# A change to a kernel

A Trainium2 kernel in raw Bass. Each change is traced through the code before it is run; then its result is given, and at the end why.

## The inputs

From the reference program:

~~~python
D_MODEL = 1024
BATCH = 1
SEQ = 512
DEPTH = 1
CHUNK = 64
MIX_WIDTH = D_MODEL
POOL_WIDTH = D_MODEL // 2
POOL_GROUPS = 4
POOL_GROUP_DIM = POOL_WIDTH // POOL_GROUPS
POOL_WINDOWS = (2, 4, 8, 16)
GDN_WIDTH = MIX_WIDTH - POOL_WIDTH
GDN_HEADS = 4
GDN_HEAD_DIM = GDN_WIDTH // GDN_HEADS
CONV_WIDTH = 4
D_FF = 4 * D_MODEL
EPS = 1e-6
IN_WIDTH = POOL_WIDTH + 4 * GDN_WIDTH + 2 * GDN_HEADS
DEPTH_2 = 2
N_MIXERS = 2
NEG_INF = -1e30
FORCE_SCORE = 1e9
N_HEADS = 16
HEAD_DIM = 64
N_KV_GROUPS = 4
HEADS_PER_GROUP = N_HEADS // N_KV_GROUPS
ATTN_WIDTH = N_HEADS * HEAD_DIM
KV_WIDTH = N_KV_GROUPS * HEAD_DIM
CMP_BLOCK = 32
CMP_STRIDE = 16
CMP_HIDDEN = 256
SEL_BLOCK = 64
SEL_TOPK = 16
WINDOW = 512
Q_BLOCK = 64
NSA_IN = ATTN_WIDTH + 6 * KV_WIDTH + 3 * N_HEADS + ATTN_WIDTH
SSM_WIDTH = D_MODEL
SSM_GROUP = 16
SSM_GROUPS = SSM_WIDTH // SSM_GROUP
SSM_STATE = 64
SCAN_CHUNK = 128
DT_MIN = 1e-3
DT_MAX = 1e-1
_drawn_inputs = setup_inputs
def setup_inputs(seed=0):
    out = dict(first_inputs(seed))
    for name, value in second_inputs(seed + 1).items():
        if name != "x":
            out[name + "_2"] = value
    return out
def setup_inputs(seed=0):
    import zlib
    import numpy as np
    out = dict(_drawn_inputs(seed))
    spreads = {}
    factors = {'norm_mix': 3.092,
     'gdn_norm': 7.112,
     'norm_mlp': 3.416,
     'l0_norm_2': 7.109,
     'l0_cmp_k_pe_2': 8.0,
     'l0_cmp_v_pe_2': 34.094,
     'l1_norm_2': 27.38,
     'l1_log_dt_2': 83.176,
     'l1_lambda_re_2': 200.0,
     'l1_lambda_im_2': 70.744,
     'l1_b_re_2': 139.92,
     'l1_b_im_2': 133.24,
     'l1_c_re_2': 130.688,
     'l1_c_im_2': 111.784,
     'final_norm_2': 23.804}
    for name, (base, spread) in spreads.items():
        noise = np.random.default_rng([zlib.crc32(name.encode()), seed]).standard_normal(out[name].shape)
        drawn = base * np.exp(spread * noise) if base else spread * noise
        out[name] = __import__('jax').numpy.asarray(drawn.astype(out[name].dtype))
    for name, factor in factors.items():
        out[name] = (out[name] * factor).astype(out[name].dtype)
    return out
~~~

## The kernel

This version passes the check below. Parts that the changes do not touch are left out, as marked.

~~~python
import numpy as np
import concourse.bass as bass
from concourse import mybir
from contextlib import ExitStack
STOP = 99
D = 1024
T = 512
KT = D // 128
TT = T // 128
EPS = 1e-6
NEG = -1e30
NHG = 4
CH = 64
NCH = T // CH
FT = 4 * D // 128
PAD = 16
PW = T + PAD
CONV = 4
NH = 16
NG = 4
DH = 64
CMPB, CMPS = 32, 16
NCMP = (T - CMPB) // CMPS + 1
SG = 64
SC = 16
SP = 64
FR = 8
NC8 = T // FR
NPAIR = SG // 2
SLOTS = dict(inp=20, out=8, up0=16, down0=16, up1=16, down1=16, nsa=16, val=4, zed=8, nout=8, sin=16, glu=16, sout=8)
TILES = dict(inp=20, out=8, up0=16, down0=8, up1=16, down1=8, nsa=16, val=4, zed=8, nout=8, sin=16, glu=16, sout=8)
def bases(counts):
    at, out = 0, {}
    for name, n in counts.items():
        out[name] = at
        at += n
    return out, at
SLOT0, NSLOT = bases(SLOTS)
TILE0, NTILE = bases(TILES)
_mid = round((2 * np.pi - 6.28125) * 2.0 ** 21) / 2.0 ** 21
TWO_PI = [6.28125, _mid, 2 * np.pi - 6.28125 - _mid]
PI32 = float(np.nextafter(np.float32(np.pi), np.float32(0)))
ROUND = 1.5 * 2.0 ** 23
CONST_W = dict(ident=128, ones=128, cumsum=128, block=128, half=256, maskneg=128, neg16=128,
               low32=128, low64=128, dist=512, cdist=TT * NCMP, cmask=TT * NCMP, slope=NH,
               invcount=4 * PAD)
CONST_AT, NCONST = bases(CONST_W)
PARAM_W = dict(norm_mix=8, norm_mlp=8, norm_final=8, l0_norm=8, l1_norm=8, final_norm=8,
               conv=12 * CONV, pool_scale=4, gdn_norm=1, a_log=16, dt_bias=16, kpe=CMPB // 2, vpe=CMPB // 2,
               d_skip=8, log_dt=NPAIR, lre=NPAIR, lim=NPAIR)
PARAM_AT, NPARAM = bases(PARAM_W)
def build(nc, A, scratch, out_dram):
    f32 = mybir.dt.float32
    ALU = mybir.AluOpType
    ACT = mybir.ActivationFunctionType
    AX = mybir.AxisListType
    i32 = mybir.dt.int32
    ctx = ExitStack()
    with ctx:
        def sb(name, shape):
            return ctx.enter_context(nc.sbuf_tensor(name, shape, f32))
        def sem(name):
            return ctx.enter_context(nc.semaphore(name))
        f32r = mybir.dt.float32r
        plan = [nc.sbuf_base + -nc.sbuf_base % 64]
        def place(name, shape, dtype=f32, over=None, at=0):
            size = 4 * int(np.prod(shape[1:]))
            if over is None:
                start = plan[0]
                plan[0] += size + -size % 64
            else:
                start = PLACE[over] + at
            PLACE[name] = start
            return nc.alloc_sbuf_tensor_at(name, shape, dtype, offset=start)
        PLACE = {}
        KB = 1024
        hT = place("hT", [128, KT, T])
        uT = place("uT", [128, KT, T])
        mixT = place("mixT", [128, KT, T])
        uH = place("uH", [128, KT, T], f32r, over="uT")
        uL = place("uL", [128, KT, T], f32r, over="mixT")
        RING_FF = 4
        RING = 4
# ... lines 84 to 87 left out
        bigB = place("bigB", [128, 16384])
        ffH = place("ffH", [128, FT // 2, T], f32r, over="bigA")
        ffL = place("ffL", [128, FT // 2, T], f32r, over="bigA", at=32 * KB)
        mH = place("mH", [128, KT, T], f32r, over="bigB")
        mL = place("mL", [128, KT, T], f32r, over="bigB", at=32 * KB)
# ... lines 93 to 99 left out
        ps = ctx.enter_context(nc.psum_tensor("ps", [128, 8, 512], f32))
        def const(name):
            a = CONST_AT[name]
            return consts[:, a:a + CONST_W[name]]
        def param(name):
            a = PARAM_AT[name]
            return params[:, a:a + PARAM_W[name]]
        def view(t, at, *dims):
            n = int(np.prod(dims))
            v = t[:, at:at + n]
            if len(dims) == 2:
                return v.rearrange("p (a b) -> p a b", b=dims[1])
            if len(dims) == 3:
                return v.rearrange("p (a b c) -> p a b c", b=dims[1], c=dims[2])
            return v
        uflat = uT[:, :, :].rearrange("p a b -> p (a b)")
        ident, ones = const("ident"), const("ones")
        projT = view(bigA, 0, 20, PW)
        qkvT = view(bigA, 20 * PW, 12, T)
        GA = TT * NHG * 128
# ... lines 120 to 124 left out
        A4T, Rr = urr
        kcT, val, AT, A8, Yy, Bm32, Bm64, aS = kbe, vb, Xx, Aa, A2, A2T, A4, A2
        gB = Mm
        abS = small[:, 0:32].rearrange("p (t c) -> p t c", c=8)
        w_ab = small[:, 32:96]
        gx, ga, ge, gl, gg, bta, gc, eg, ekd, beg = (small[:, 96 + 16 * i:112 + 16 * i] for i in range(10))
        nalog = small[:, 256:272]
        egl = small[:, 272:304]
        Sst = view(mixT[:, :, :].rearrange("p a b -> p (a b)"), 4 * T, 2, 512)
        vnew = mixT[:, 6, :]
        l2n = mixT[:, 4:6, :]
        sq_qk = view(bigB, 12288, 8, T)
        gdnO = view(uflat, 0, NHG, T)
        w_pool = view(bigB, 0, 4, 128)
        ptmp = [bigB[:, 1024:1024 + PW], bigB[:, 2048:2048 + PW]]
        pooled = view(bigB, 4096, 4, T)
        eps_ap, one_ap, zero_ap = small[:, 304:305], small[:, 305:306], small[:, 307:308]
# ... lines 142 to 163 left out
        UNITS = [(t, half, qt) for t in range(KT) for half in range(2) for qt in range(TT)]
# ... lines 165 to 173 left out
        BWT = [view(bigB, 4096 * i, NPAIR, 128) for i in range(2)]
# ... lines 175 to 181 left out
        CA = [view(uflat, 0, NPAIR, 128), view(mixT[:, :, :].rearrange("p a b -> p (a b)"), 0, NPAIR, 128)]
# ... lines 183 to 224 left out
        tile_evicted = sem("tile_evicted")
        rms_sq, rms_sum, rms_std, rms_out = sem("rms_squares"), sem("rms_sum"), sem("rms_std"), sem("rms_out")
# ... lines 227 to 229 left out
        ab_ready, ab_copied = sem("ab_ready"), sem("ab_copied")
        pooled_done, pool_mm, pool_out = sem("pooled"), sem("pool_product"), sem("pool_out")
        conv_step, conv_silu = sem("conv_step"), sem("conv_silu")
        l2_sq, l2_sum, l2_std, l2_out = sem("l2_squares"), sem("l2_sum"), sem("l2_std"), sem("l2_out")
        gate_a, gate_b = sem("gate_scalar_engine"), sem("gate_vector_engine")
        gate_mm = sem("gate_cumsum")
        row_mm, row_dec, row_exp, dec_exp = sem("row_sums"), sem("row_masked"), sem("row_exp"), sem("decay_ready")
# ... lines 237 to 242 left out
        m_lead, m_split = sem("mixed_lead"), sem("mixed_split")
        out_done = sem("out_written")
        LIM = {1: 40, 2: 40, 3: 40, 4: 184, 5: 256}.get(STOP, 2 * NSLOT)
        block = ctx.enter_context(nc.Block())
        ROUNDS = ["attn", "attnT", "ktok", "vtok", "gram", "AT", "A2", "A2T", "R2", "A4", "A4T", "R4",
                  "A8", "R8", "X32", "Y32", "R32", "X64", "Y64", "R64", "val", "kcT"]
        def hd(x, tt, h):
            return x[:, tt, h * 128:(h + 1) * 128]
        @block.sync
        def _(sp):
            for j in range(RING):
                sp.dma_start(raw[:, j, :], A["wstream"][j]).then_inc(half_loaded[j], 16)
            with sp.Fori(1, LIM // RING) as m:
                for j in range(RING):
                    sp.wait_ge(half_split, m * RING + j - RING + 1)
                    sp.dma_start(raw[:, j, :], A["wstream"][m * RING + j]).then_inc(half_loaded[j], 16)
            if STOP < 99:
                for q in (s_wab, s_wpool, s_param, s_const):
                    sp.wait_ge(q, 16)
        @block.tensor
        def _(pe):
            u_parts = (uH, uL)
            def rms_pe(n):
                for k in range(KT):
                    pe.wait_ge(rms_sq, n * KT + k + 1)
                    i = pe.matmul(ps[:, 4, :], ones, uT[:, k, :], start=k == 0, stop=k == KT - 1)
                i.then_inc(rms_sum, 1)
            def product(out, left, right, first, last):
                (lh, ll), (rh, rl) = left, right
                pe.matmul(out, lh, rh, start=first, stop=False)
                pe.matmul(out, lh, rl, start=False, stop=False)
                return pe.matmul(out, ll, rh, start=False, stop=last)
            def half_slot(out, n, j, right, first, last, ready=None):
                pe.wait_ge(half_split, n + 1)
                for k in range(4):
                    if ready is not None:
                        pe.wait_ge(ready[0], ready[1] + k + 1)
                    i = product(out, (wh[:, j, k * 128:(k + 1) * 128], wl[:, j, k * 128:(k + 1) * 128]),
                                right(k), first and k == 0, last and k == 3)
                i.then_inc(half_used, 1)
            def tile_group(name, m, x, first=False, ready=None):
                for t in range(4):
                    if not first:
                        pe.wait_ge(tile_evicted, m * 4 + TILE0[name] + t - 3)
                    for h in range(2):
                        half_slot(ps[:, t, :], m * 8 + 2 * SLOT0[name] + 2 * t + h, (2 * t + h) % RING,
                                  lambda k: (x[0][:, h * 4 + k, :], x[1][:, h * 4 + k, :]), h == 0, h == 1,
                                  (ready[0], ready[1] + 4 * h) if ready is not None and t == 0 else None)
            def linear(name, x=(uH, uL), first=False, ready=None):
                tile_group(name, 0, x, first=first, ready=ready)
                with pe.Fori(1, TILES[name] // 4) as m:
                    tile_group(name, m, x)
            pe.wait_ge(s_const, 16)
            rms_pe(0)
            linear("inp", first=True, ready=(rms_out, 0))
            if STOP <= 1:
                return
            pe.wait_ge(wab_split, 2)
            for tt in range(TT):
                for k in range(KT):
                    tok = slice(tt * 128, (tt + 1) * 128)
                    i = product(ps[:, 5, tt * 8:(tt + 1) * 8], (uH[:, k, tok], uL[:, k, tok]),
                                (wabH[:, k * 8:(k + 1) * 8], wabL[:, k * 8:(k + 1) * 8]), k == 0, k == KT - 1)
            i.then_inc(ab_ready, 1)
            pe.wait_ge(s_wpool, 16)
            for g in range(4):
                pe.wait_ge(pooled_done, g + 1)
                pe.wait_ge(tile_evicted, TILES["inp"])
                pe.matmul(ps[:, g, :], w_pool[:, g, :], pooled[:, g, :], start=True, stop=True).then_inc(pool_mm, 1)
            for i in range(8):
                pe.wait_ge(l2_sq, i + 1)
                if i < 1:
                    pe.wait_ge(ab_copied, 1)
                if i >= 2:
                    pe.wait_ge(l2_std, i - 1)
                pe.matmul(ps[:, 4 + i % 2, :], ones, sq_qk[:, i, :], start=True, stop=True).then_inc(l2_sum, 1)
            pe.wait_ge(gate_b, 2)
            pe.wait_ge(pool_out, 4)
            pe.matmul(ps[:, 0, 0:16], const("cumsum"), gg, start=True, stop=True)
            pe.matmul(ps[:, 0, 16:32], const("block"), gg, start=True, stop=True)
            for c in range(2):
                i = pe.matmul(ps[:, 0, 32 + 16 * c:48 + 16 * c], const("half")[:, 128 * c:128 * c + 128], gg,
                              start=True, stop=True)
            i.then_inc(gate_mm, 1)
            for tt in range(TT):
                if tt == 0:
                    pe.wait_ge(gate_b, 3)
                    pe.wait_ge(l2_std, 8)
                for h in range(NHG):
                    i = pe.matmul(ps[:, 4 + tt, h * 128:(h + 1) * 128], hd(gB, tt, h), const("cumsum"),
                                  start=True, stop=True)
                i.then_inc(row_mm, 1)
            if STOP <= 2:
                return
            def qk(i, tt, h):
                return qkvT[:, i * 4 + h, tt * 128:(tt + 1) * 128]
            def operands(name, tt, h):
# ... lines 340 to 361 left out
                    "kcT": lambda: (hd(kbe, tt, h), hd(Rr, tt, h)),
                }[name]()
            pe.wait_ge(l2_out, 8)
            pe.wait_ge(dec_exp, TT)
            pe.wait_ge(row_exp, TT)
            for r, name in enumerate(ROUNDS):
                for tt in range(TT):
# ... lines 369 to 382 left out
            for c in range(NCH):
                tt, half = c // 2, c % 2
                P = slice(64 * half, 64 * half + 64)
                S = Sst[:, c % 2, :]
# ... lines 387 to 468 left out
            for tt in range(TT):
                if tt >= 2:
                    pe.wait_ge(cs_x, tt - 1)
                for t in range(KT):
                    for half in range(2):
                        P = slice(64 * half, 64 * half + 64)
# ... lines 475 to 487 left out
            def scores(u):
                t, half, qt = UNITS[u]
                P = slice(64 * half, 64 * half + 64)
                W = (qt + 1) * 128
                if u >= 2:
                    pe.wait_ge(at_s, u - 1)
                for b in range(2):
                    i = pe.matmul(ps[:, u % 2 * 2 + b, 0:W], nsT[P, t, qt * 128:(qt + 1) * 128],
                                  nsT[P, 12 + 2 * b + t // 4, 0:W], start=True, stop=True)
                i.then_inc(at_qk, 1)
            def turn(u):
                t, half, qt = UNITS[u]
                pe.wait_ge(at_p, u + 1)
                if u >= 1:
                    pe.wait_ge(at_ev, u)
                for b in range(2):
                    for kt in range(qt + 1):
                        i = pe.transpose(ps[:, 4 + b, kt * 128:(kt + 1) * 128], prob[:, u % 3, b, kt * 128:(kt + 1) * 128], ident)
                i.then_inc(at_t, 1)
# ... lines 507 to 554 left out
            def lag_kernel(m):
                if m >= 2:
                    pe.wait_ge(k_ev, m - 1)
                for q in range(4):
                    for half in range(2):
                        pair = m * 4 + q
                        P = slice(64 * half, 64 * half + 64)
# ... lines 562 to 569 left out
            def chunk_outputs(m):
                if m >= 2:
                    pe.wait_ge(y_ev, m - 1)
                for q in range(8):
                    for half in range(2):
                        pair = m * 8 + q
                        g = 2 * pair + half
                        P = slice(64 * half, 64 * half + 64)
# ... lines 578 to 605 left out
        def _(act):
            count = [0]
            def own(i):
                count[0] += 1
                i.then_inc(acc_, 1)
                act.wait_ge(acc_, count[0])
# ... lines 612 to 614 left out
            act.dma_start(w_ab, A["w_ab"]).then_inc(s_wab, 16)
            act.dma_start(bigB[:, 0:512], A["w_pool"]).then_inc(s_wpool, 16)
            def rms_act(n):
                for k in range(KT):
                    act.activation(uT[:, k, :], hT[:, k, :], ACT.Square).then_inc(rms_sq, 1)
                act.wait_ge(rms_sum, n + 1)
                act.activation(rms[:, :], ps[:, 4, :], ACT.Sqrt, scale=1.0 / D, bias=eps_ap).then_inc(rms_std, 1)
            full = [0]
            def lead(dst):
                n = full[0]
                full[0] += 1
                act.wait_ge(x_full, n + 1)
                act.activation(dst, xs[:, n % 2, :], ACT.Copy).then_inc(x_lead, 1)
            act.wait_ge(s_x, 16)
            act.wait_ge(pads0, 3)
            rms_act(0)
            for k in range(KT):
                lead(uH[:, k, :])
            def evict(name, lo, hi, f):
                with act.Fori(lo // 4, hi // 4) as m:
                    for j in range(4):
                        act.wait_ge(half_used, m * 8 + 2 * SLOT0[name] + 2 * j + 2)
                        f(m * 4 + j, ps[:, j, :]).then_inc(tile_evicted, 1)
            def silu_convolved(lo):
                with act.Fori(lo, lo + 4) as n:
                    act.wait_ge(conv_step, n * 4 + 4)
                    act.activation(qkvT[:, n, :], qkvT[:, n, :], ACT.Silu).then_inc(conv_silu, 1)
                    if lo < 8:
                        act.wait_ge(conv_silu, n + 1)
                        act.activation(sq_qk[:, n, :], qkvT[:, n, :], ACT.Square).then_inc(l2_sq, 1)
            evict("inp", 0, 12, lambda n, p: act.activation(projT[:, n, PAD:PW], p, ACT.Copy))
            silu_convolved(0)
            evict("inp", 12, 16, lambda n, p: act.activation(projT[:, n, PAD:PW], p, ACT.Copy))
            silu_convolved(4)
            evict("inp", 16, 20, lambda n, p: act.activation(projT[:, n, PAD:PW], p, ACT.Silu))
            silu_convolved(8)
            for g in range(4):
                act.wait_ge(pool_mm, g + 1)
                act.activation(mixT[:, g, :], ps[:, g, :], ACT.Copy, scale=param("pool_scale")[:, g:g + 1]).then_inc(pool_out, 1)
            for i in range(8):
                act.wait_ge(l2_sum, i + 1)
                if i >= 2:
                    act.wait_ge(l2_out, i - 1)
                act.activation(l2n[:, i % 2, :], ps[:, 4 + i % 2, :], ACT.Sqrt, bias=eps_ap).then_inc(l2_std, 1)
            act.wait_ge(gate_b, 1)
            own(act.activation(ge, ga, ACT.Exp, scale=-1.0))
            act.activation(gl, ge, ACT.Ln, bias=one_ap).then_inc(gate_a, 1)
            act.activation(nalog, param("a_log"), ACT.Exp).then_inc(gate_a, 1)
            act.activation(bta.rearrange("p (t h) -> p t h", h=4), abS[:, :, 4:8], ACT.Sigmoid).then_inc(gate_a, 1)
            act.wait_ge(gate_b, 4)
            act.activation(eg, ps[:, 0, 0:16], ACT.Exp).then_inc(gate_a, 1)
            act.activation(egl, ps[:, 0, 32:64], ACT.Exp).then_inc(gate_a, 1)
            act.activation(ekd, gl, ACT.Exp).then_inc(gate_a, 1)
            for tt in range(TT):
                act.wait_ge(row_dec, tt + 1)
                for h in range(NHG):
                    i = act.activation(hd(dec, tt, h), hd(dec, tt, h), ACT.Exp, bias=gc[:, tt * 4 + h:tt * 4 + h + 1])
                i.then_inc(dec_exp, 1)
            for tt in range(TT):
                act.wait_ge(row_mm, tt + 1)
                act.activation(A4T[:, tt, :], ps[:, 4 + tt, :], ACT.Exp).then_inc(row_exp, 1)
            act.wait_ge(rnd_ev, 4 * (ROUNDS.index("gram") + 1))
            act.wait_ge(pool_out, 4)
            for g in range(4):
                act.activation(mH[:, g, :], mixT[:, g, :], ACT.Copy).then_inc(m_lead, 1)
            if STOP <= 3:
                return
            for c in range(NCH):
                act.wait_ge(sc_o, c + 1)
                src = ps[:, 5 + 2 * (c % 2), 0:NHG * CH].rearrange("p (h c) -> p h c", c=CH)
                act.activation(gdnO[:, :, c * CH:(c + 1) * CH], src, ACT.Copy).then_inc(sc_oe, 1)
            act.wait_ge(sc_oe, NCH)
            sq = urr[1].rearrange("p a b -> p (a b)")
            for h in range(NHG):
                act.activation(sq[:, h * T:(h + 1) * T], gdnO[:, h, :], ACT.Square).then_inc(go_sq, 1)
            for h in range(NHG):
                act.wait_ge(go_sum, h + 1)
                act.activation(qkvT[:, h, :], ps[:, 4 + h, :], ACT.Sqrt, scale=1.0 / 128, bias=eps_ap).then_inc(go_std, 1)
            for h in range(NHG):
                lead(mH[:, 4 + h, :])
            act.wait_ge(tile_evicted, TILE0["out"] + 8)
            rms_act(1)
            for x, n in enumerate("kv"):
# ... lines 698 to 702 left out
            for part in range(2):
                name = f"up{part}"
                if part:
                    act.wait_ge(tile_evicted, TILE0[name])
                with act.Fori(0, FT // 8) as m:
                    for j in range(4):
                        act.wait_ge(half_used, m * 8 + 2 * SLOT0[name] + 2 * j + 2)
                        act.activation(relu[:, j, :], ps[:, j, :], ACT.Relu).then_inc(tile_evicted, 1)
                        act.wait_ge(tile_evicted, m * 4 + TILE0[name] + j + 1)
                        act.wait_ge(ff_room, m * 4 + part * FT // 2 + j + 1)
                        act.activation(squared[:, j, :], relu[:, j, :], ACT.Square).then_inc(ff_sq, 1)
# ... lines 714 to 750 left out
            for n in range(len(UNITS) + 2):
                if n < len(UNITS):
                    t, half, qt = UNITS[n]
                    W = (qt + 1) * 128
# ... lines 755 to 759 left out
                if n >= 2:
                    u = n - 2
                    W = (UNITS[u][2] + 1) * 128
# ... lines 763 to 784 left out
            def store_b(c):
                for ri in range(2):
                    for q in range(2):
                        act.wait_ge(bt_mm, c * 4 + ri * 2 + q + 1)
                        act.activation(BWT[ri].rearrange("p g c -> p (g c)")[:, (c * 8 + q * 4) * 128:(c * 8 + q * 4 + 4) * 128],
                                       ps[:, 4 + q, :], ACT.Copy).then_inc(bt_ev, 1)
# ... lines 791 to 810 left out
            def store_kernel(m):
                act.wait_ge(k_mm, m + 1)
                n = m % 4
                act.activation(Kl[:, n * 8:n * 8 + 8, :].rearrange("p (q h) c -> p h q c", h=2),
                               ps[0:SC, m % 2 * 2:m % 2 * 2 + 2, :].rearrange("p h (q c) -> p h q c", c=128),
                               ACT.Copy).then_inc(k_ev, 1)
            def fill_lags(part):
                act.wait_ge(k_ev, (part + 1) * 4)
                for j in range(FR):
                    act.dma_start(Tm[112 - 16 * j:128 - 16 * j, :, 16 * j:128], Kl[:, :, 0:128 - 16 * j]).then_inc(t_in, 16)
            def store_y(part):
                for m in range(2 * part, 2 * part + 2):
                    act.wait_ge(y_mm, m + 1)
                    act.activation(uc[:, m * 16:m * 16 + 16, :].rearrange("p (q h) c -> p h q c", h=2),
                                   ps[:, 4 + m % 2 * 2:6 + m % 2 * 2, :].rearrange("p h (q c) -> p h q c", c=NC8),
                                   ACT.Copy).then_inc(y_ev, 1)
                act.wait_ge(y_ev, 2 * part + 2)
                act.dma_start(scratch["y"][part], uc[:, part * 32:part * 32 + 32, :]).then_inc(y_stored, 16)
            def load_y(part):
                act.wait_ge(y_stored, 16 * part + 16)
                by_group = scratch["y"][part].rearrange("(j c) (t g) n -> g c t j n", c=SC, g=8)
                for g in range(8):
                    for t in range(4):
                        act.dma_start(yF[16 * g:16 * g + 16, 4 * part + t, :].rearrange("p (j n) -> p j n", n=NC8),
                                      by_group[g, :, t]).then_inc(y_in, 16)
            def gelu(part):
                for k in range(4 * part, 4 * part + 4):
                    act.wait_ge(y_d, k + 1)
                    act.activation(yD[:, k, :], yD[:, k, :], ACT.Gelu_apprx_tanh).then_inc(y_act, 1)
                    act.wait_ge(y_act, k + 1)
                    act.activation(uH[:, k, :], yD[:, k, :], ACT.Copy).then_inc(y_lead, 1)
# ... lines 842 to 857 left out
            with act.Fori(0, 4) as m:
                for x in range(2):
                    act.wait_ge(half_used, m * 8 + 2 * SLOT0["glu"] + 4 * x + 4)
                    act.wait_ge(tile_evicted, m * 4 + TILE0["glu"] + 2 * x - 2)
                    act.activation(sg[:, x, :], ps[:, 2 * x + 1, :], ACT.Sigmoid).then_inc(glu_s, 1)
                for x in range(2):
                    act.wait_ge(glu_m, m * 2 + x + 1)
                    act.activation(mH[:, m * 2 + x, :], gprod[:, x, :], ACT.Copy).then_inc(glu_lead, 1)
            act.wait_ge(tile_evicted, NTILE)
            rms_act(5)
            act.wait_ge(rms_out, 6 * KT)
            act.dma_start(out_dram, hT[:, :, :]).then_inc(out_done, 16)
            act.wait_ge(out_done, 16)
        @block.gpsimd
        def _(pool):
            def split_weights(lo, hi):
                hi = min(hi, LIM)
                if hi <= lo:
                    return
                with pool.Fori(lo // RING, hi // RING) as m:
                    for j in range(RING):
                        pool.wait_ge(half_loaded[j], m * 16 + 16)
                        if lo:
                            pool.wait_ge(half_used, m * RING + j - RING + 1)
                        pool.tensor_tensor(wh[:, j, :], raw[:, j, :], zero_ap.to_broadcast([128, 512]), ALU.add).then_inc(half_lead, 1)
                        pool.wait_ge(half_lead, m * RING + j + 1)
                        pool.tensor_tensor(wl[:, j, :], raw[:, j, :], wh[:, j, :].bitcast(f32), ALU.subtract).then_inc(half_split, 1)
            pool.memset(projT[:, :, 0:PAD], 0.0).then_inc(pads0, 1)
            pool.memset(eps_ap, EPS).then_inc(pads0, 1)
            pool.memset(one_ap, 1.0).then_inc(pads0, 1)
            pool.memset(zero_ap, 0.0).then_inc(pads0, 1)
            pool.wait_ge(pads0, 4)
            def split_small(loaded, done, w, parts):
                pool.wait_ge(loaded, 16)
                pool.tensor_copy(parts[0][:, :], w).then_inc(done, 1)
                pool.wait_ge(done, 1)
                pool.tensor_tensor(parts[1][:, :], w, parts[0][:, :].bitcast(f32), ALU.subtract).then_inc(done, 1)
            split_weights(0, RING)
            split_weights(RING, 2 * 12)
            split_small(s_wab, wab_split, w_ab, (wabH, wabL))
            split_weights(2 * 12, 2 * SLOT0["out"] + RING)
            for g in range(4):
                pool.wait_ge(m_lead, g + 1)
                if g == 0:
                    pool.wait_ge(rnd_ev, 4 * (ROUNDS.index("A8") + 1))
                pool.tensor_tensor(mL[:, g, :], mixT[:, g, :], mH[:, g, :].bitcast(f32), ALU.subtract).then_inc(m_split, 1)
            split_weights(2 * SLOT0["out"] + RING, 2 * SLOT0["nsa"])
            split_small(s_wgate, wgate_split, w_gate, (wgH, wgL))
            split_weights(2 * SLOT0["nsa"], 2 * SLOT0["nout"] + RING)
# ... lines 907 to 916 left out
            pool.wait_ge(tables, 1)
            pool.wait_ge(half_used, 2 * SLOT0["glu"])
            for c in range(4):
                gs = slice(16 + c * 4, 20 + c * 4)
# ... lines 921 to 935 left out
        def _(dve):
            count = [0]
            def own(i):
                count[0] += 1
                i.then_inc(dvc, 1)
                dve.wait_ge(dvc, count[0])
            full, split = [0], [0]
            def rest(dst, leading):
                n = split[0]
                split[0] += 1
                dve.wait_ge(x_lead, n + 1)
                return dve.tensor_tensor(dst, xs[:, n % 2, :], leading.bitcast(f32), ALU.subtract)
            def rms_dve(n, weight, dst):
                dve.wait_ge(rms_std, n + 1)
                own(dve.reciprocal(rms[:, :], rms[:, :]))
                for k in range(KT + 1):
                    if k < KT:
# ... lines 953 to 959 left out
                        else:
                            dve.scalar_tensor_tensor(dst[:, k, :], hT[:, k, :], param(weight)[:, k:k + 1], rms[:, :],
                                                     ALU.mult, ALU.mult).then_inc(rms_out, 1)
                    if k and dst is None:
                        rest(uL[:, k - 1, :], uH[:, k - 1, :]).then_inc(rms_out, 1)
            def residual(name):
                with dve.Fori(0, 2) as m:
                    for j in range(4):
                        per = 2 * SLOTS[name] // TILES[name]
                        dve.wait_ge(half_used, (m * 4 + j + 1) * per + 2 * SLOT0[name])
                        dve.tensor_tensor(hT[:, m * 4 + j, :], hT[:, m * 4 + j, :], ps[:, j, :], ALU.add).then_inc(tile_evicted, 1)
            dve.wait_ge(s_param, 16)
            dve.wait_ge(s_x, 16)
# ... lines 973 to 976 left out
            for g in range(4):
                dve.wait_ge(tile_evicted, g + 1)
                w, src = 1, projT[:, g, :]
                for d in range(g + 1):
# ... lines 981 to 986 left out
                i = dve.tensor_tensor(pooled[:, g, :], mean[:, PAD:PW], projT[:, g, PAD:PW], ALU.subtract)
                i.then_inc(pooled_done, 1)
                dve.wait_ge(pooled_done, g + 1)
            cw = param("conv")
            with dve.Fori(0, 12) as n:
                dve.wait_ge(tile_evicted, n + 5)
                x = projT[:, n + 4, :]
                y = qkvT[:, n, :]
                dve.tensor_scalar(y, projT[:, n + 4, PAD - 3:PW - 3], cw[:, bass.ds(n * CONV, 1)], None, ALU.mult).then_inc(conv_step, 1)
                for i in range(1, CONV):
                    dve.wait_ge(conv_step, n * 4 + i)
                    dve.scalar_tensor_tensor(y, projT[:, n + 4, PAD - 3 + i:PW - 3 + i], cw[:, bass.ds(n * CONV + i, 1)], y,
                                             ALU.mult, ALU.add).then_inc(conv_step, 1)
            dve.wait_ge(ab_ready, 1)
            dve.tensor_copy(abS.rearrange("p t c -> p (t c)"), ps[:, 5, 0:32]).then_inc(ab_copied, 1)
            dve.wait_ge(ab_copied, 1)
            own(dve.tensor_tensor(gx.rearrange("p (t h) -> p t h", h=4), abS[:, :, 0:4],
                                  param("dt_bias").rearrange("p (t h) -> p t h", h=4), ALU.add))
            own(dve.tensor_scalar(gg, gx, -1.0, None, ALU.mult))
            dve.tensor_tensor(ga, gx, gg, ALU.max).then_inc(gate_b, 1)
            for i in range(8):
                dve.wait_ge(l2_std, i + 1)
                own(dve.reciprocal(l2n[:, i % 2, :], l2n[:, i % 2, :]))
                dve.scalar_tensor_tensor(qkvT[:, i, :], qkvT[:, i, :], 128 ** -0.5 if i < 4 else 1.0, l2n[:, i % 2, :],
                                         ALU.mult, ALU.mult).then_inc(l2_out, 1)
            dve.wait_ge(gate_a, 3)
            own(dve.scalar_tensor_tensor(gx, gx, 0.0, gl, ALU.max, ALU.add))
            dve.scalar_tensor_tensor(gg, gx, -1.0, nalog, ALU.mult, ALU.mult).then_inc(gate_b, 1)
            dve.wait_ge(gate_b, 2)
            dve.wait_ge(pool_mm, 4)
            dve.tensor_copy(gB.rearrange("p t (h c) -> p (t h) c", c=128),
                            gg.unsqueeze(2).to_broadcast([128, 16, 128])).then_inc(gate_b, 1)
            dve.wait_ge(gate_mm, 1)
            own(dve.tensor_copy(gc, ps[:, 0, 0:16]))
            dve.tensor_tensor(gl, ps[:, 0, 16:32], gc, ALU.subtract).then_inc(gate_b, 1)
            dve.wait_ge(gate_a, 4)
            own(dve.tensor_tensor(beg, bta, eg, ALU.mult))
            mneg = const("maskneg").unsqueeze(1).to_broadcast([128, 4, 128])
            for tt in range(TT):
                dve.wait_ge(row_mm, tt + 1)
                dve.scalar_tensor_tensor(dec[:, tt, :].rearrange("p (h c) -> p h c", c=128),
                                         ps[:, 4 + tt, :].rearrange("p (h c) -> p h c", c=128), -1.0, mneg,
                                         ALU.mult, ALU.add).then_inc(row_dec, 1)
            if STOP <= 2:
                return
            dve.wait_ge(dec_exp, TT)
            dve.wait_ge(gate_a, 6)
            def masked(dst, tt, mask):
                return dve.tensor_tensor(dst[:, tt, :].rearrange("p (h c) -> p h c", c=128),
                                         Mm[:, tt, :].rearrange("p (h c) -> p h c", c=128),
                                         const(mask).unsqueeze(1).to_broadcast([128, 4, 128]), ALU.mult)
# ... lines 1038 to 1041 left out
                    def by_head(dst, scalars):
                        for h in range(NHG):
                            i = dve.tensor_scalar(hd(dst, tt, h), p[:, h * 128:(h + 1) * 128],
                                                  scalars[:, tt * 4 + h:tt * 4 + h + 1], None, ALU.mult)
                        return i
# ... lines 1047 to 1090 left out
            for c in range(NCH):
                tt, half = c // 2, c % 2
                P = slice(64 * half, 64 * half + 64)
# ... lines 1094 to 1137 left out
            for x, name in enumerate(("kpe", "vpe")):
                for g in range(NG):
                    for par in range(2):
                        P = slice(64 * par, 64 * par + 64)
# ... lines 1142 to 1154 left out
            def wide(x):
                return x.unsqueeze(2).to_broadcast([128, NH, NCMP])
# ... lines 1157 to 1174 left out
            def shift(u):
                t, half, qt = UNITS[u]
                W = (qt + 1) * 128
# ... lines 1178 to 1189 left out
            def weigh(u):
                t, half, qt = UNITS[u]
                W = (qt + 1) * 128
                dve.wait_ge(at_e, u + 1)
                own(dve.reciprocal(asum[:, u % 3, :], asum[:, u % 3, :]))
                own(dve.tensor_tensor(asum[:, u % 3, :], asum[:, u % 3, :], gate[:, qt, 1:3, half * 8 + t], ALU.mult))
                for b in range(2):
                    i = dve.tensor_scalar(prob[:, u % 3, b, 0:W], prob[:, u % 3, b, 0:W], asum[:, u % 3, b:b + 1], None, ALU.mult)
                i.then_inc(at_p, 1)
            def finish(t):
                dve.wait_ge(at_v, 8 * (t + 1))
                if t >= 2:
                    dve.wait_ge(at_o, t - 1)
                dve.tensor_tensor(xs[:, t % 2, :], ps[:, 6 + t % 2, :], zsT[:, t, :], ALU.mult).then_inc(x_full, 1)
            def finish_rest(t):
                rest(uL[:, t, :], uH[:, t, :]).then_inc(at_o, 1)
# ... lines 1206 to 1232 left out
            def cmul(o_re, o_im, a_re, a_im, b_re, b_im, ta, tb, last=None):
                own(dve.tensor_tensor(ta, a_re, b_re, ALU.mult))
                own(dve.tensor_tensor(tb, a_im, b_im, ALU.mult))
                own(dve.tensor_tensor(o_re, ta, tb, ALU.subtract))
                own(dve.tensor_tensor(ta, a_re, b_im, ALU.mult))
                own(dve.tensor_tensor(tb, a_im, b_re, ALU.mult))
                i = dve.tensor_tensor(o_im, ta, tb, ALU.add)
                if last is None:
                    own(i)
                return i
# ... lines 1243 to 1282 left out
            def powers_of_b(c):
                gs = slice(c * 8, c * 8 + 8)
                bb = [bc[q][:, gs, :].unsqueeze(2).to_broadcast([128, 8, FR, SC]) for q in range(2)]
                pp = [p[:, 0:FR, gs].rearrange("p k g -> p g k").unsqueeze(3).to_broadcast([128, 8, FR, SC]) for p in (Pr, Pi)]
                if c:
                    dve.wait_ge(bt_mm, 4 * c)
                o = [x.rearrange("p (g j c) -> p g j c", g=8, j=FR) for x in baS]
                tv = [x.rearrange("p (g j c) -> p g j c", g=8, j=FR) for x in tmpS]
                i = cmul(o[0], o[1], pp[0], pp[1], bb[0], bb[1], *tv, last=True)
                i.then_inc(ba_done, 1)
                dve.wait_ge(ba_done, c + 1)
# ... lines 1294 to 1399 left out
def slots(w):
    k, m = w.shape
    return w.reshape(k // 128, 128, m // 128, 128).transpose(2, 1, 0, 3).reshape(m // 128, 128, k)
def by_partition(v):
    return v.reshape(-1, 128).T
def tall(w):
    return w.reshape(-1, 128, w.shape[1]).transpose(1, 0, 2).reshape(128, -1)
def lay_out(i):
# ... lines 1408 to 1440 left out
    t = dict(norm_mix=by_partition(i["norm_mix"]), norm_mlp=by_partition(i["norm_mlp"]),
# ... lines 1442 to 1445 left out
             a_log=np.broadcast_to(np.tile(i["a_log"][0], TT), (128, 16)),
             dt_bias=np.broadcast_to(np.tile(i["dt_bias"][0], TT), (128, 16)),
# ... lines 1448 to 1453 left out
HEAD_ORDER = [(2 * gp + g2) * 4 + r for gp in range(2) for r in range(4) for g2 in range(2)]
HALF_ORDER = HEAD_ORDER[0::2] + HEAD_ORDER[1::2]
def kernel(**inputs):
# ... lines 1457 to 1460 left out
    A = {n: nc.dram_tensor(n, v.shape, mybir.dt.from_np(v.dtype), kind="ExternalInput").ap() for n, v in arrays.items()}
    out = nc.dram_tensor("out", (128, KT, T), mybir.dt.float32, kind="ExternalOutput").ap()
    scratch = {"u": nc.dram_tensor("u_scratch", (128, KT, T), mybir.dt.float32).ap(),
               "y": nc.dram_tensor("y_scratch", (2, 128, SG // 2, NC8), mybir.dt.float32).ap()}
# ... lines 1465 to 1469 left out
~~~

## The check

Each version is built for the chip and then run in the instruction-level simulator with its race detector on. The run must end, and the outputs must be finite and agree with the reference within bounds. A version can fail by a data race, a semaphore race, a deadlock, NaN or inf, wrong values, a read of memory that it has not written, or a refusal by the build. The simulator fills memory that was never written with NaN and refuses most reads of bytes that still belong to an earlier tile.

## Change 1, to the kernel above

~~~diff
--- before.py
+++ after.py
@@ -294,9 +294,7 @@
                     tile_group(name, m, x)
             pe.wait_ge(s_const, 16)
             rms_pe(0)
-            linear("inp", first=True, ready=(rms_out, 0))
-            if STOP <= 1:
-                return
+            tile_group("inp", 0, u_parts, first=True, ready=(rms_out, 0))
             pe.wait_ge(wab_split, 2)
             for tt in range(TT):
                 for k in range(KT):
@@ -304,34 +302,42 @@
                     i = product(ps[:, 5, tt * 8:(tt + 1) * 8], (uH[:, k, tok], uL[:, k, tok]),
                                 (wabH[:, k * 8:(k + 1) * 8], wabL[:, k * 8:(k + 1) * 8]), k == 0, k == KT - 1)
             i.then_inc(ab_ready, 1)
+            def l2_sums(lo):
+                for i in range(lo, lo + 4):
+                    pe.wait_ge(l2_sq, i + 1)
+                    if i < 1:
+                        pe.wait_ge(ab_copied, 1)
+                    if i >= 2:
+                        pe.wait_ge(l2_std, i - 1)
+                    pe.matmul(ps[:, 4 + i % 2, :], ones, sq_qk[:, i, :], start=True, stop=True).then_inc(l2_sum, 1)
+            tile_group("inp", 1, u_parts)
+            tile_group("inp", 2, u_parts)
             pe.wait_ge(s_wpool, 16)
             for g in range(4):
                 pe.wait_ge(pooled_done, g + 1)
-                pe.wait_ge(tile_evicted, TILES["inp"])
-                pe.matmul(ps[:, g, :], w_pool[:, g, :], pooled[:, g, :], start=True, stop=True).then_inc(pool_mm, 1)
-            for i in range(8):
-                pe.wait_ge(l2_sq, i + 1)
-                if i < 1:
-                    pe.wait_ge(ab_copied, 1)
-                if i >= 2:
-                    pe.wait_ge(l2_std, i - 1)
-                pe.matmul(ps[:, 4 + i % 2, :], ones, sq_qk[:, i, :], start=True, stop=True).then_inc(l2_sum, 1)
+                if g >= 2:
+                    pe.wait_ge(pool_out, g - 1)
+                pe.matmul(ps[:, 6 + g % 2, :], w_pool[:, g, :], pooled[:, g, :], start=True, stop=True).then_inc(pool_mm, 1)
+            tile_group("inp", 3, u_parts)
+            l2_sums(0)
             pe.wait_ge(gate_b, 2)
             pe.wait_ge(pool_out, 4)
-            pe.matmul(ps[:, 0, 0:16], const("cumsum"), gg, start=True, stop=True)
-            pe.matmul(ps[:, 0, 16:32], const("block"), gg, start=True, stop=True)
+            pe.matmul(ps[:, 6, 0:16], const("cumsum"), gg, start=True, stop=True)
+            pe.matmul(ps[:, 6, 16:32], const("block"), gg, start=True, stop=True)
             for c in range(2):
-                i = pe.matmul(ps[:, 0, 32 + 16 * c:48 + 16 * c], const("half")[:, 128 * c:128 * c + 128], gg,
+                i = pe.matmul(ps[:, 6, 32 + 16 * c:48 + 16 * c], const("half")[:, 128 * c:128 * c + 128], gg,
                               start=True, stop=True)
             i.then_inc(gate_mm, 1)
+            tile_group("inp", 4, u_parts)
             for tt in range(TT):
                 if tt == 0:
                     pe.wait_ge(gate_b, 3)
-                    pe.wait_ge(l2_std, 8)
+                pe.wait_ge(tile_evicted, 17 + tt)
                 for h in range(NHG):
-                    i = pe.matmul(ps[:, 4 + tt, h * 128:(h + 1) * 128], hd(gB, tt, h), const("cumsum"),
+                    i = pe.matmul(ps[:, tt, h * 128:(h + 1) * 128], hd(gB, tt, h), const("cumsum"),
                                   start=True, stop=True)
                 i.then_inc(row_mm, 1)
+            l2_sums(4)
             if STOP <= 2:
                 return
             def qk(i, tt, h):
@@ -362,6 +368,8 @@
                     "kcT": lambda: (hd(kbe, tt, h), hd(Rr, tt, h)),
                 }[name]()
             pe.wait_ge(l2_out, 8)
+            pe.wait_ge(gate_a, 5)
+            pe.wait_ge(gate_b, 4)
             pe.wait_ge(dec_exp, TT)
             pe.wait_ge(row_exp, TT)
             for r, name in enumerate(ROUNDS):
@@ -644,26 +652,28 @@
                         act.activation(sq_qk[:, n, :], qkvT[:, n, :], ACT.Square).then_inc(l2_sq, 1)
             evict("inp", 0, 12, lambda n, p: act.activation(projT[:, n, PAD:PW], p, ACT.Copy))
             silu_convolved(0)
-            evict("inp", 12, 16, lambda n, p: act.activation(projT[:, n, PAD:PW], p, ACT.Copy))
-            silu_convolved(4)
-            evict("inp", 16, 20, lambda n, p: act.activation(projT[:, n, PAD:PW], p, ACT.Silu))
-            silu_convolved(8)
-            for g in range(4):
-                act.wait_ge(pool_mm, g + 1)
-                act.activation(mixT[:, g, :], ps[:, g, :], ACT.Copy, scale=param("pool_scale")[:, g:g + 1]).then_inc(pool_out, 1)
-            for i in range(8):
-                act.wait_ge(l2_sum, i + 1)
-                if i >= 2:
-                    act.wait_ge(l2_out, i - 1)
-                act.activation(l2n[:, i % 2, :], ps[:, 4 + i % 2, :], ACT.Sqrt, bias=eps_ap).then_inc(l2_std, 1)
             act.wait_ge(gate_b, 1)
             own(act.activation(ge, ga, ACT.Exp, scale=-1.0))
             act.activation(gl, ge, ACT.Ln, bias=one_ap).then_inc(gate_a, 1)
             act.activation(nalog, param("a_log"), ACT.Exp).then_inc(gate_a, 1)
             act.activation(bta.rearrange("p (t h) -> p t h", h=4), abS[:, :, 4:8], ACT.Sigmoid).then_inc(gate_a, 1)
+            for g in range(4):
+                act.wait_ge(pool_mm, g + 1)
+                act.activation(mixT[:, g, :], ps[:, 6 + g % 2, :], ACT.Copy, scale=param("pool_scale")[:, g:g + 1]).then_inc(pool_out, 1)
+            def l2_norms(lo):
+                for i in range(lo, lo + 4):
+                    act.wait_ge(l2_sum, i + 1)
+                    if i >= 2:
+                        act.wait_ge(l2_out, i - 1)
+                    act.activation(l2n[:, i % 2, :], ps[:, 4 + i % 2, :], ACT.Sqrt, bias=eps_ap).then_inc(l2_std, 1)
+            evict("inp", 12, 16, lambda n, p: act.activation(projT[:, n, PAD:PW], p, ACT.Copy))
+            silu_convolved(4)
+            l2_norms(0)
+            evict("inp", 16, 20, lambda n, p: act.activation(projT[:, n, PAD:PW], p, ACT.Silu))
+            silu_convolved(8)
             act.wait_ge(gate_b, 4)
-            act.activation(eg, ps[:, 0, 0:16], ACT.Exp).then_inc(gate_a, 1)
-            act.activation(egl, ps[:, 0, 32:64], ACT.Exp).then_inc(gate_a, 1)
+            act.activation(eg, ps[:, 6, 0:16], ACT.Exp).then_inc(gate_a, 1)
+            act.activation(egl, ps[:, 6, 32:64], ACT.Exp).then_inc(gate_a, 1)
             act.activation(ekd, gl, ACT.Exp).then_inc(gate_a, 1)
             for tt in range(TT):
                 act.wait_ge(row_dec, tt + 1)
@@ -672,7 +682,8 @@
                 i.then_inc(dec_exp, 1)
             for tt in range(TT):
                 act.wait_ge(row_mm, tt + 1)
-                act.activation(A4T[:, tt, :], ps[:, 4 + tt, :], ACT.Exp).then_inc(row_exp, 1)
+                act.activation(A4T[:, tt, :], ps[:, tt, :], ACT.Exp).then_inc(row_exp, 1)
+            l2_norms(4)
             act.wait_ge(rnd_ev, 4 * (ROUNDS.index("gram") + 1))
             act.wait_ge(pool_out, 4)
             for g in range(4):
@@ -893,9 +904,8 @@
                 pool.wait_ge(done, 1)
                 pool.tensor_tensor(parts[1][:, :], w, parts[0][:, :].bitcast(f32), ALU.subtract).then_inc(done, 1)
             split_weights(0, RING)
-            split_weights(RING, 2 * 12)
             split_small(s_wab, wab_split, w_ab, (wabH, wabL))
-            split_weights(2 * 12, 2 * SLOT0["out"] + RING)
+            split_weights(RING, 2 * SLOT0["out"] + RING)
             for g in range(4):
                 pool.wait_ge(m_lead, g + 1)
                 if g == 0:
@@ -987,16 +997,6 @@
                 i = dve.tensor_tensor(pooled[:, g, :], mean[:, PAD:PW], projT[:, g, PAD:PW], ALU.subtract)
                 i.then_inc(pooled_done, 1)
                 dve.wait_ge(pooled_done, g + 1)
-            cw = param("conv")
-            with dve.Fori(0, 12) as n:
-                dve.wait_ge(tile_evicted, n + 5)
-                x = projT[:, n + 4, :]
-                y = qkvT[:, n, :]
-                dve.tensor_scalar(y, projT[:, n + 4, PAD - 3:PW - 3], cw[:, bass.ds(n * CONV, 1)], None, ALU.mult).then_inc(conv_step, 1)
-                for i in range(1, CONV):
-                    dve.wait_ge(conv_step, n * 4 + i)
-                    dve.scalar_tensor_tensor(y, projT[:, n + 4, PAD - 3 + i:PW - 3 + i], cw[:, bass.ds(n * CONV + i, 1)], y,
-                                             ALU.mult, ALU.add).then_inc(conv_step, 1)
             dve.wait_ge(ab_ready, 1)
             dve.tensor_copy(abS.rearrange("p t c -> p (t c)"), ps[:, 5, 0:32]).then_inc(ab_copied, 1)
             dve.wait_ge(ab_copied, 1)
@@ -1004,11 +1004,24 @@
                                   param("dt_bias").rearrange("p (t h) -> p t h", h=4), ALU.add))
             own(dve.tensor_scalar(gg, gx, -1.0, None, ALU.mult))
             dve.tensor_tensor(ga, gx, gg, ALU.max).then_inc(gate_b, 1)
-            for i in range(8):
-                dve.wait_ge(l2_std, i + 1)
-                own(dve.reciprocal(l2n[:, i % 2, :], l2n[:, i % 2, :]))
-                dve.scalar_tensor_tensor(qkvT[:, i, :], qkvT[:, i, :], 128 ** -0.5 if i < 4 else 1.0, l2n[:, i % 2, :],
-                                         ALU.mult, ALU.mult).then_inc(l2_out, 1)
+            cw = param("conv")
+            def convolve(lo, hi):
+                with dve.Fori(lo, hi) as n:
+                    dve.wait_ge(tile_evicted, n + 5)
+                    x = projT[:, n + 4, :]
+                    y = qkvT[:, n, :]
+                    dve.tensor_scalar(y, projT[:, n + 4, PAD - 3:PW - 3], cw[:, bass.ds(n * CONV, 1)], None, ALU.mult).then_inc(conv_step, 1)
+                    for i in range(1, CONV):
+                        dve.wait_ge(conv_step, n * 4 + i)
+                        dve.scalar_tensor_tensor(y, projT[:, n + 4, PAD - 3 + i:PW - 3 + i], cw[:, bass.ds(n * CONV + i, 1)], y,
+                                                 ALU.mult, ALU.add).then_inc(conv_step, 1)
+            def normalise(lo):
+                for i in range(lo, lo + 4):
+                    dve.wait_ge(l2_std, i + 1)
+                    own(dve.reciprocal(l2n[:, i % 2, :], l2n[:, i % 2, :]))
+                    dve.scalar_tensor_tensor(qkvT[:, i, :], qkvT[:, i, :], 128 ** -0.5 if i < 4 else 1.0, l2n[:, i % 2, :],
+                                             ALU.mult, ALU.mult).then_inc(l2_out, 1)
+            convolve(0, 8)
             dve.wait_ge(gate_a, 3)
             own(dve.scalar_tensor_tensor(gx, gx, 0.0, gl, ALU.max, ALU.add))
             dve.scalar_tensor_tensor(gg, gx, -1.0, nalog, ALU.mult, ALU.mult).then_inc(gate_b, 1)
@@ -1016,17 +1029,20 @@
             dve.wait_ge(pool_mm, 4)
             dve.tensor_copy(gB.rearrange("p t (h c) -> p (t h) c", c=128),
                             gg.unsqueeze(2).to_broadcast([128, 16, 128])).then_inc(gate_b, 1)
+            normalise(0)
             dve.wait_ge(gate_mm, 1)
-            own(dve.tensor_copy(gc, ps[:, 0, 0:16]))
-            dve.tensor_tensor(gl, ps[:, 0, 16:32], gc, ALU.subtract).then_inc(gate_b, 1)
+            own(dve.tensor_copy(gc, ps[:, 6, 0:16]))
+            dve.tensor_tensor(gl, ps[:, 6, 16:32], gc, ALU.subtract).then_inc(gate_b, 1)
             dve.wait_ge(gate_a, 4)
             own(dve.tensor_tensor(beg, bta, eg, ALU.mult))
+            convolve(8, 12)
             mneg = const("maskneg").unsqueeze(1).to_broadcast([128, 4, 128])
             for tt in range(TT):
                 dve.wait_ge(row_mm, tt + 1)
                 dve.scalar_tensor_tensor(dec[:, tt, :].rearrange("p (h c) -> p h c", c=128),
-                                         ps[:, 4 + tt, :].rearrange("p (h c) -> p h c", c=128), -1.0, mneg,
+                                         ps[:, tt, :].rearrange("p (h c) -> p h c", c=128), -1.0, mneg,
                                          ALU.mult, ALU.add).then_inc(row_dec, 1)
+            normalise(4)
             if STOP <= 2:
                 return
             dve.wait_ge(dec_exp, TT)
~~~

### Trace

1. Hunks in order.
- PE: `linear("inp")` becomes `tile_group("inp", 0)`. The ab product (bank 5) follows, then groups 1 and 2.
- PE: pool products move to banks 6/7, behind `pool_out` for g >= 2, and lose `wait_ge(tile_evicted, TILES["inp"])`. Next come group 3, `l2_sums(0)` (banks 4/5), gate sums in bank 6, group 4, row sums in banks 0..3, and `l2_sums(4)`.
- PE: extra waits `gate_a` 5 and `gate_b` 4 before ROUNDS.
- ACT: the gate activations and the `mixT` writes move before the eviction of tiles 12..15. `l2_norms(0)` follows `silu_convolved(4)`. `silu_convolved(8)` precedes `eg`, and `l2_norms(4)` follows `row_exp`.
- Pool: `split_small` for `w_ab` moves ahead of `split_weights(RING, ...)`.
- DVE: gate preparation comes before the convolutions. `convolve(0, 8)` comes early and `convolve(8, 12)` after `beg`. `normalise(0)` and `normalise(4)` are split.

2. Weight stream and ab product. Does the new order on Pool starve PE? Pool splits halves 0..3, then w_ab, then half 4 onward behind `half_used` >= 1. PE group 0 uses halves 0..7 and increments `half_used`. It needs no `wab_split`, so Pool proceeds. After group 0, PE waits for `wab_split` 2, which is already on its way. Bank 5 is written by the product and read by DVE after `ab_ready`. `l2_sums(0)` waits for `ab_copied` 1 before bank 5 is reused. This closes.

3. Groups 0..2. With m=1, t=0 the wait is `tile_evicted` >= 1; with m=2, t=3 it is 8. ACT evicts tiles 0..11 in its first `evict`, so groups 1 and 2 complete. DVE pooling for g=0..3 needs `tile_evicted` 1..4. PE's pool products need `pooled_done` 1..4 and `s_wpool`. All are reachable.

4. PSUM of the pool products. Bank 6 is written at g=0, then at g=2 behind `pool_out` 1. Bank 7 is written at g=1, then at g=3 behind `pool_out` 2. Gate sums enter bank 6 behind `pool_out` 4. Row sums enter bank tt behind `tile_evicted` 17+tt, so tile 16+tt is out. The operands remain SBUF for PE with PSUM output, and ACT/DVE read PSUM, which the Trainium skill permits. No bank conflict appears here.

5. The removed wait. What did `pe.wait_ge(tile_evicted, TILES["inp"])` protect? The placements read `uL = place("uL", ..., over="mixT")`, and `place` gives the same start with `at=0`. Both have shape [128, KT, T] with 4-byte elements, so `mixT[:, g, :]` is byte for byte `uL[:, g, :]`: 2048 bytes per partition at offset 2048*g. `u_parts = (uH, uL)` is what every group streams. In `product`, `pe.matmul(out, lh, rl, ...)` reads uL. Formerly `pool_mm` 1 implied 20 evicted tiles, hence no remaining input reads of uL.

6. Now ACT executes `act.wait_ge(pool_mm, g + 1)` and writes `mixT[:, g, :]`, while PE still has groups 3 and 4 to run. For g=0 and g=1, PE's waits at g=2 (`pool_out` >= 1) and g=3 (`pool_out` >= 2) put those writes before group 3. Group 3 then reads pooled outputs in place of the low parts for k=0 and k=1, in a fixed order.

7. Are the writes for g=2 and g=3 ordered against group 3? PE issues the g=3 product, then tile 12. Its waits are `tile_evicted` >= 9 (4*3+0-3), met by the first ACT eviction loop before the `mixT` writes, and `half_split` >= 25, raised by Pool. Pool's waits are on `half_loaded`, `half_used` and `half_lead`, none of which derives from `pool_out`. In tile 12, h=0 reads k=2 and k=3 of uL. ACT writes `mixT[:, 2, :]` after `pool_mm` 3 and `mixT[:, 3, :]` after `pool_mm` 4. The first PE wait that covers those writes is `pool_out` 4, after group 3, or `tile_evicted` 13 for tile 16. For tile 12, nothing orders the write of bytes 4096..8191 of mixT with PE's reads. The engines are unsynchronised except through semaphores, as the architecture page of the Trainium skill states. This is a data race.

8. Does ACT reach that write? Before it come `silu_convolved(0)`, needing `conv_step` 16, and `gate_b` 1. DVE posts `gate_b` 1 after the ab copy, then runs `convolve(0, 8)` with waits `tile_evicted` 5..12, all reached. The last step of trip n=3 gives `conv_step` 16. ACT raises `gate_a` to 3 and then enters the mixT loop. PE stands at pool products or beyond. Both racing accesses are therefore reached.

9. Same alias in `l2n = mixT[:, 4:6, :]`. `l2_norms(0)` writes it after `l2_sum` 1..4, which group 3 precedes on PE. Group 4 still reads uL for k=4 and k=5 on tiles 16..19. `l2_std` 1 and 2 are awaited by `l2_sums(0)`, but the writes for i=2 and i=3 are not awaited before group 4. For tile 16, `tile_evicted` 13 comes from an eviction issued before `l2_norms(0)`, so it does not cover them. DVE's `normalise(0)` also writes l2n during this span. More of the same fault.

10. Does the new gate chain also close on itself? DVE after `normalise(0)` waits for `gate_mm` 1, posts `gate_b` 4, then does `dve.wait_ge(gate_a, 4)` before `convolve(8, 12)`. `conv_step` then stands at 8*4=32. ACT's fourth `gate_a` increment is on `eg`, and `silu_convolved(8)` precedes it, whose first trip waits `conv_step` >= 8*4+4=36. Only `convolve(8, 12)` can raise it. Count of `gate_a` before that: gl, nalog, bta = 3. ACT and DVE wait for each other for ever. This hang is certain if the run gets that far.

11. Order of the two. The unordered mixT/uL pair occurs at PE tile 12. The hang needs ACT past the eviction of tiles 16..19, so PE must have run groups 3 and 4 already. The race therefore lies earlier on every schedule.

12. Remaining places. `sq_qk` occupies bigB words 12288..16383, clear of `pooled` (4096..6143), `w_pool` (0..511) and `ptmp` (up to 2575). `gB = Mm` is still written after `pool_mm` 4; its placement is left out. No new operand form appears.

13. Forecast. Two faults stand: the mixT writes land on uL while input groups 3 and 4 still read it, with no ordering for g=2 and g=3, and the later `gate_a` 4 / `conv_step` 36 cycle hangs ACT and DVE. The race is met first and should be reported by the race detector; the hang is the alternative if the accesses are not flagged as they happen.

Verdict before the run: it fails with a data race (chance of passing: 2 in 100).

### Result

The version read memory that it had not written, or went out of bounds.

~~~text
RuntimeError: Attempt to read data for sbuf tensor uL_53 (id: 10) accessed memory that's potentially conflicting with
  - mixT_51 (line 74, 
~~~

## Trying a fix

Steps 5 to 7 found it: the refused read is of `uL_53`, id 10, and the conflicting tensor is `mixT_51`, line 74, where the message is cut. Steps 9 and 10 add `l2n` and the `gate_a` cycle. Groups 3 and 4 must precede mixT writes; `convolve(8, 12)` must precede `normalise(0)`.

~~~diff
--- before.py
+++ after.py
@@ -313,4 +313,6 @@
             tile_group("inp", 1, u_parts)
             tile_group("inp", 2, u_parts)
+            tile_group("inp", 3, u_parts)
+            tile_group("inp", 4, u_parts)
             pe.wait_ge(s_wpool, 16)
             for g in range(4):
@@ -319,5 +321,4 @@
                     pe.wait_ge(pool_out, g - 1)
                 pe.matmul(ps[:, 6 + g % 2, :], w_pool[:, g, :], pooled[:, g, :], start=True, stop=True).then_inc(pool_mm, 1)
-            tile_group("inp", 3, u_parts)
             l2_sums(0)
             pe.wait_ge(gate_b, 2)
@@ -329,5 +330,4 @@
                               start=True, stop=True)
             i.then_inc(gate_mm, 1)
-            tile_group("inp", 4, u_parts)
             for tt in range(TT):
                 if tt == 0:
@@ -658,7 +658,4 @@
             act.activation(nalog, param("a_log"), ACT.Exp).then_inc(gate_a, 1)
             act.activation(bta.rearrange("p (t h) -> p t h", h=4), abS[:, :, 4:8], ACT.Sigmoid).then_inc(gate_a, 1)
-            for g in range(4):
-                act.wait_ge(pool_mm, g + 1)
-                act.activation(mixT[:, g, :], ps[:, 6 + g % 2, :], ACT.Copy, scale=param("pool_scale")[:, g:g + 1]).then_inc(pool_out, 1)
             def l2_norms(lo):
                 for i in range(lo, lo + 4):
@@ -669,7 +666,10 @@
             evict("inp", 12, 16, lambda n, p: act.activation(projT[:, n, PAD:PW], p, ACT.Copy))
             silu_convolved(4)
-            l2_norms(0)
             evict("inp", 16, 20, lambda n, p: act.activation(projT[:, n, PAD:PW], p, ACT.Silu))
             silu_convolved(8)
+            for g in range(4):
+                act.wait_ge(pool_mm, g + 1)
+                act.activation(mixT[:, g, :], ps[:, 6 + g % 2, :], ACT.Copy, scale=param("pool_scale")[:, g:g + 1]).then_inc(pool_out, 1)
+            l2_norms(0)
             act.wait_ge(gate_b, 4)
             act.activation(eg, ps[:, 6, 0:16], ACT.Exp).then_inc(gate_a, 1)
@@ -1022,5 +1022,5 @@
                     dve.scalar_tensor_tensor(qkvT[:, i, :], qkvT[:, i, :], 128 ** -0.5 if i < 4 else 1.0, l2n[:, i % 2, :],
                                              ALU.mult, ALU.mult).then_inc(l2_out, 1)
-            convolve(0, 8)
+            convolve(0, 12)
             dve.wait_ge(gate_a, 3)
             own(dve.scalar_tensor_tensor(gx, gx, 0.0, gl, ALU.max, ALU.add))
@@ -1036,5 +1036,4 @@
             dve.wait_ge(gate_a, 4)
             own(dve.tensor_tensor(beg, bta, eg, ALU.mult))
-            convolve(8, 12)
             mneg = const("maskneg").unsqueeze(1).to_broadcast([128, 4, 128])
             for tt in range(TT):
~~~

ACT now waits for `half_used` 40 before any mixT or l2n write, so every read of `uL` by the input groups is over. `conv_step` reaches 48 before DVE needs `gate_a` 4, which opens the cycle. The early gate work and the new banks stay. The remaining risk lies in left-out placements: `gB`, `dec` or `A4T` could overlap `sq_qk`, whose last four tiles are still read after the row sums. That seems less likely than not. Chance of passing: 77 in 100.

The patched version passed the check.

The passing run bears out the new order. It does not test the `gate_a` hunks alone, and the patched version was not run on a chip. The patch cures the fault but gives up overlapping the pooled products and first norms with groups 3 and 4, and on PE the gate sums now also come after group 4. "must precede `normalise(0)`" holds only for the patched ACT order; before `dve.wait_ge(gate_a, 4)` had sufficed. The forecast's overlap risk guessed at left-out placements.

## Why change 1 failed

The rule is the check's: most reads of bytes that belong to another tensor are refused, a product's read of `uL` among them, even where semaphores order the write before the read. PE's g=2 product waits for `pool_out` 1, so `mixT[:, 0, :]` is always written before tile 12, whose k=0 product reads `uL[:, 0, :]`. That is likely the read reported.

In the kernel before the change, `linear("inp")` put all five input groups on PE before the pool products, and ACT wrote mixT only behind `pool_mm`, so nothing wrote mixT while the input groups still read uL.

By the code a chip would be harmed: groups 3 and 4 would multiply by pooled outputs instead of low parts (not run).

The trace in hindsight. Steps 5 and 6 reached the cause; the ranking failed. Step 6 wrote that group 3 "reads pooled outputs in place of the low parts for k=0 and k=1, in a fixed order", then left that ordered overlap unclassified. Steps 11 and 13 ranked only the race of step 7 against the hang, as if an alias fault had to be reported as a race. Tile 12 reads k=0 before k=2, so the refusal of the k=0 read was due first. The unordered pairs of steps 7 and 9 do stand in the code, but no run shows them. Step 7 is wrong about the first PE wait that covers the writes for g=2 and g=3: it is `l2_std` 1 in `l2_sums(0)`, before `pool_out` 4, since ACT runs `l2_norms(0)` after the mixT loop. That wait still follows group 3, so the race on tile 12 is unaffected.

Step 10's cycle also holds: `gate_a` stops at 3 while `silu_convolved(8)` waits for `conv_step` 36. The patched version lacks it, because `convolve(0, 12)` brings `conv_step` to 48 before `dve.wait_ge(gate_a, 4)`. That hang was not run.

To carry over. When a change starts writing a buffer earlier, and that buffer shares bytes with another through `place(..., over=...)`, list the remaining reads under the other name. Unless it is one of the few reads that the check does not refuse, a read under the other name that semaphores order after the write, with no write under its own name in between, is an ownership fault in this check, certain on every schedule that reaches it, and ranks before a race whose accesses come later.
